# A change to a kernel

A Trainium2 kernel in raw Bass. Each change is traced through the code before it is run; then its result is given, and at the end why.

## The inputs

From the reference program:

~~~python
D_MODEL = 1024
BATCH = 1
SEQ = 512
DEPTH = 2
DEC_BATCH = 8
DEC_SEQ = 1
PAST_LEN = 1024
PAGE_SIZE = 128
N_A_LAYERS = DEPTH // 2
N_B_LAYERS = DEPTH - N_A_LAYERS
A_HEADS = 8
A_DK = D_MODEL // A_HEADS
A_DV = D_MODEL // A_HEADS
CONV_W = 4
CHUNK = 64
A_QKV = 2 * A_HEADS * A_DK + A_HEADS * A_DV
A_IN = A_QKV + A_HEADS * A_DV + 2 * A_HEADS
B_HEADS = 16
B_KV_HEADS = 4
B_HD = D_MODEL // B_HEADS
B_GROUP = B_HEADS // B_KV_HEADS
WINDOW = 128
BLOCK = 128
ROT_DIM = B_HD // 4
ROPE_THETA = 500000.0
D_FF = 2816
N_EXPERTS = 8
TOP_K = 2
D_FF_EXPERT = 1024
N_DENSE = (DEPTH + 1) // 2
N_MOE = DEPTH // 2
EPS = 1e-6
kernel_name = "yoco_gdn_swa_sink_moe_step"
~~~

The reference program's inputs, by name, type and shape:

~~~text
x_prompt: float32 [1, 512, 1024]
x_sample: float32 [8, 1, 1024]
state_conv: float32 [1, 8, 3, 3072]
state_delta: float32 [1, 8, 8, 128, 128]
cache_k_win: float32 [8, 128, 4, 64]
cache_v_win: float32 [8, 128, 4, 64]
a_norm: float32 [1, 1024]
a_w_in: float32 [1, 1024, 4112]
a_conv_w: float32 [1, 4, 3072]
a_A_log: float32 [1, 8]
a_dt_bias: float32 [1, 8]
a_o_norm: float32 [1, 128]
a_w_out: float32 [1, 1024, 1024]
kv_norm: float32 [1024]
w_kv: float32 [1024, 512]
k_norm: float32 [64]
b_norm: float32 [1, 1024]
b_w_q: float32 [1, 1024, 1024]
b_q_norm: float32 [1, 64]
b_sinks: float32 [1, 16]
b_w_o: float32 [1, 1024, 1024]
ffn_norm: float32 [2, 1024]
dense_w_gu: float32 [1, 1024, 5632]
dense_w_down: float32 [1, 2816, 1024]
moe_router: float32 [1, 1024, 8]
moe_router_b: float32 [1, 8]
moe_w_gu: float32 [1, 8, 1024, 2048]
moe_w_down: float32 [1, 8, 1024, 1024]
~~~

## The kernel

This version passes the check below. Parts that the changes do not touch are left out, as marked.

~~~python
from contextlib import ExitStack
import numpy as np
import concourse.bass as bass
from concourse import mybir
F32 = mybir.dt.float32
F32R = mybir.dt.float32r
I32 = mybir.dt.int32
ALU = mybir.AluOpType
ACT = mybir.ActivationFunctionType
AX = mybir.AxisListType.X
ds = bass.ds
D = 1024
KT = D // 128
TP, TS = 512, 8
NT = TP + TS
# ... lines 16 to 19 left out
NCH = TP // C
FF = 2816
NFF = FF // 128
NE, FE = 8, 1024
SLOTS = 160
BASE = 128
OVER = SLOTS - BASE
FAR = 65536
ROUNDS = -(-NT // SLOTS)
BH, BKV, HD = 16, 4, 64
# ... lines 30 to 35 left out
CI, CONE, CU, CHALFEYE = (128 * i for i in range(4))
# ... lines 37 to 47 left out
CFIRST = CHEAD + 16
CPAIR = CFIRST + (NCH + 1) * NE
# ... lines 50 to 57 stand in the diff
NVEC = 43
def constants():
# ... lines 60 to 65 left out
    at = i % 64
# ... lines 67 to 97 left out
    t[:, CPAIR:CPAIR + 2] = i[:, None] % BH // 8 == np.arange(2)[None, :]
    t[:TS, CLIVE] = 1.0
# ... lines 100 to 106 stand in the diff
        self.eng, self.sem, self.base, self.k = eng, sem, base, 0
    def link(self, ins):
# ... lines 109 to 116 left out
    return [ctx.enter_context(nc.sbuf_tensor(f"{name}_{part}", [128, KT, NT], F32R)) for part in ("hi", "lo")]
def placed(nc, name, shape, dt, at):
    return nc.alloc_sbuf_tensor_at(name, shape, dt, offset=at)
# ... lines 120 to 122 left out
    def sb(name, shape, dt=F32):
        c.base[name] = -(-nc.sbuf_base // 32) * 32
        return ctx.enter_context(nc.sbuf_tensor(name, shape, dt))
    c.sem = lambda name: nc.alloc_semaphore(name=name)
# ... lines 127 to 132 left out
    c.scratch = sb("scratch", [128, 2, NT])
    c.pair = sb("pair", [128, 2, NT])
    c.P = ctx.enter_context(nc.psum_tensor("P", [128, 8, 512], F32))
# ... lines 136 to 139 left out
def cols(c, at, n=128):
    return c.cst[:, at:at + n] if at < NEARLY else c.late[:, at - NEARLY:at - NEARLY + n]
# ... lines 142 to 145 left out
def load_chunk(c, sp, number, s, src, wait=True):
# ... lines 147 to 158 left out
    else:
        dst = c.w_raw[:, s, 0:k_tiles * width].rearrange("p (k f) -> p k f", k=k_tiles)
        half = k_tiles // 2
        parts = [(dst[:, 0:half], src[:, 0:half]), (dst[:, half:], src[:, half:])]
    for to, of in parts:
# ... lines 164 to 173 left out
class Stream:
# ... lines 175 to 178 left out
    def piece(self, g, raw, *split):
# ... lines 180 to 182 left out
        to = lambda ap: ap.rearrange("p (k i g d) -> p k i g d", k=KT, i=2, g=2)[:, :, :, g]
# ... lines 184 to 186 left out
    def start(self, c, sp, wait=True):
# ... lines 188 to 195 left out
    def split_hi(self, nc, c, act, i, j):
        full = 16 * self.parts
        act.wait_ge(c.raw_loaded[j % 2], i * full + (16 * self.base + full * (j // 2 + 1)))
        for g in range(self.pieces):
            raw, hi = self.piece(g, c.w_raw[:, j % 2], c.w_hi[:, j % 2])
            ins = nc.scalar.activation(hi, raw, ACT.Copy)
        ins.then_inc(c.hi_done, 1)
    def split_lo(self, nc, c, dve, i, j):
        dve.wait_ge(c.hi_done, self.number(i, j) + 1)
        for g in range(self.pieces):
            raw, hi, lo = self.piece(g, c.w_raw[:, j % 2], c.w_hi[:, j % 2], c.w_lo[:, j % 2])
            ins = nc.vector.tensor_tensor(lo, raw, hi.bitcast(F32), ALU.subtract)
        ins.then_inc(c.lo_done, 1)
def over(eng, n, body):
# ... lines 210 to 264 left out
def load_phase(nc, c, io, L, st):
    xt, rows, crow, srow, junk = L.x_tokens, L.vector_rows, L.conv_rows, L.state_rows, L.square_junk
# ... lines 267 to 270 left out
    ab_cleared, L.ab_loaded = c.sem("gate_cleared"), c.sem("gate_loaded")
    ident = cols(c, CI)
# ... lines 273 to 371 left out
    sem = lambda s: c.sem(f"in_{s}")
# ... lines 373 to 520 left out
        ins = three_products(nc, out, w_hi[:, k], w_lo[:, k], c.x_hi[:, k], c.x_lo[:, k], k == 0, k == KT - 1)
    return ins
LEVELS = (2, 4, 8, 16, 32)
HL = AH // 2
# ... lines 525 to 528 left out
        self.at = {who: 0 for who in steps}
    def done(self, ins, who, i, *steps):
        for step in steps:
# ... lines 532 to 538 left out
def delta_phase(nc, c, io, L, sp_next, early, split):
# ... lines 540 to 553 left out
    sem = lambda s: c.sem(f"delta_{s}")
# ... lines 555 to 560 left out
    L.s_stored, L.stored = s_stored, stored
    gates_pe, gates_dve = sem("gates_pe"), sem("gates_dve")
    ident, ones = cols(c, CI), cols(c, CONE)
    both = (0, 1)
    bank = lambda g, b: c.P[:, 4 * g + b].rearrange("p (h x) -> p h x", h=HL)
    half = lambda g, b, i: c.P[:, 4 * g + b, 256 * i:256 * i + 256].rearrange("p (h x) -> p h x", h=HL)
# ... lines 567 to 581 left out
    S = L.s_state
# ... lines 583 to 597 left out
    with nc.Block() as block:
# ... lines 599 to 618 left out
        def _(pool):
# ... lines 620 to 667 left out
                    chain[g].done(nc.gpsimd.tensor_tensor(big("S", g, n + 1), big("S", g, n), per_head(small("e_last", g, n)), ALU.mult),
                                  "pool", n, "S_dec")
# ... lines 670 to 691 left out
            for n in range(NCH):
                more, last = n + 1 < NCH, n == NCH - 1
# ... lines 694 to 729 left out
        def _(pe):
# ... lines 731 to 738 left out
            def blocks(to, lhs, rhs):
# ... lines 740 to 776 left out
            def first(g, n):
# ... lines 778 to 914 left out
            for n in range(NCH):
                more, last = n + 1 < NCH, n == NCH - 1
# ... lines 917 to 989 left out
        def _(act):
# ... lines 991 to 1084 left out
            for n in range(NCH):
                more, last = n + 1 < NCH, n == NCH - 1
# ... lines 1087 to 1132 left out
        def _(dve):
# ... lines 1134 to 1167 left out
            def first(g, n):
# ... lines 1169 to 1233 left out
            def sample_pads():
                dve.wait_ge(s_cleared, 3)
                for i, part in enumerate((1, 0)):
                    to = pads[i].rearrange("p (h b) j -> p h (b j)", b=TS)[:, :, ::TS + 1]
# ... lines 1238 to 1290 left out
            for n in range(NCH):
                more, last = n + 1 < NCH, n == NCH - 1
# ... lines 1293 to 1377 left out
        self.nc, self.c, self.st = nc, c, st
# ... lines 1379 to 1464 left out
def gate_up_tensor(nc, c, pe, number, at, ready, gate_read, up_read, j, norm=None):
# ... lines 1466 to 1478 left out
def dense_phase(nc, c, io, inward, st_gu, st_down, sp_next, L, onward, nxt, sems):
# ... lines 1480 to 1482 left out
    with nc.Block() as block:
# ... lines 1484 to 1500 left out
        def _(pe):
# ... lines 1502 to 1509 left out
            def down(i, last):
# ... lines 1511 to 1597 left out
class ExpertChunks:
    def __init__(self, c, raw, hi, lo):
        self.raw, self.hi, self.lo = raw, hi, lo
# ... lines 1601 to 1609 left out
        self.at = {what: m for m, what in enumerate(order)}
    def source(self, io, m):
        kind, e, q = self.order[m]
        if kind == "down":
            return io["moe_w_down"][0][e][q * 128:(q + 1) * 128]
        half = slice(0, FE) if kind == "gate" else slice(FE, 2 * FE)
# ... lines 1616 to 1620 left out
    def split_hi(self, nc, act, r, m):
# ... lines 1622 to 1624 left out
        nc.scalar.activation(self.hi[m % 6], self.raw[s], ACT.Copy).then_inc(self.hi_done, 1)
    def split_lo(self, nc, dve, r, m):
        dve.wait_ge(self.hi_done, r * self.n + (m + 1))
        dve.wait_ge(self.used, r * self.n + (m + 3))
        nc.vector.tensor_tensor(self.lo[m % 6], self.raw[m % len(self.raw)], self.hi[m % 6].bitcast(F32),
                                ALU.subtract).then_inc(self.lo_done, 1)
    def wait_used(self, eng, r, m):
        eng.wait_ge(self.used, r * self.n + (m + 9))
# ... lines 1633 to 1639 stand in the diff
     counted, slots_ready, g_diff, g_exp, picked, indexed, index_ready, rel_ready) = (sem(s) for s in
        ("h_turned", "h_copied", "h_squared", "gained", "logits_ready", "ms_ready", "root_ready", "rstd_ready", "hs_ready",
         "hs_stored", "own", "chosen_ready", "counted", "slots_ready", "g_diff", "g_exp", "picked", "indexed", "index_ready",
         "rel_ready"))
    (round_open, passed, x_turned, x_scaled, xo_done, x_hi_done, x_lo_done, sg_done, f_done, f_turned, f_hi_done, f_lo_done,
     fo_done, y_act, y_dve, near_in, summed, stored) = (sem(s) for s in
        ("round_open", "passed", "x_turned", "x_scaled", "xo_done", "x_hi_done", "x_lo_done", "sg_done", "f_done", "f_turned",
         "f_hi_done", "f_lo_done", "fo_done", "y_act", "y_dve", "near_in", "summed", "stored"))
# ... lines 1648 to 1654 stand in the diff
    y_stored = [sem("y_stored0"), sem("y_stored1")]
    far_in = [sem(f"far_in{n}") for n in range(NCH + 1)]
    NB = NCH + 1
    blocks = [(n, 128 if n < NCH else TS) for n in range(NB)]
# ... lines 1659 to 1671 left out
    xr_over = [x_lo[0:OVER, (2 + e) * D:(3 + e) * D] for e in range(2)]
    x_f = c.pair[:].rearrange("p a t -> p (a t)")[:, 0:D]
    near = [x_lo[:, n * D:(n + 1) * D] for n in range(NCH)] + [x_f[0:TS]]
# ... lines 1675 to 1683 stand in the diff
    of_group = lambda b: c.P[b * OVER:(b + 1) * OVER, 6, 0:256]
    place_bank = (4, 0, 2, 6, 4)
    wide = lambda bank: c.P[:, bank:bank + 2]
    flat2 = lambda ap: ap.rearrange("p (b f) -> p b f", b=2)
    gain = c.vec[:, VF + 8:VF + 8 + KT].unsqueeze(2)
    ident = cols(c, CI)
    n_tiles = KT
    lg, one, two, cand, tmp, chosen, past, comb, slots, kept, rel = (L.r_work[:, i] for i in range(11))
# ... lines 1692 to 1698 left out
    with nc.Block() as block:
        @block.sync
        def _(sp):
            st.rest(c, sp)
            bound = sp.alloc_register("sp_rounds")
            with sp.Fori(0, bound) as r:
                sp.sem_inc(round_open, 1)
                def store_y(e):
                    done = y_stored[e % 2]
                    sp.wait_ge(y_act, r * (NE - 1) + (e + 1))
                    sp.sem_inc(passed, 1)
                    sp.wait_ge(y_dve, r * (NE - 1) + (e + 1))
                    sp.sem_inc(passed, 1)
                    base = r * (NE * SLOTS) + e * SLOTS
                    sp.dma_start(ys[ds(base, BASE)], y_rows[e % 2][:, 0:D]).then_inc(done, 16)
                    for b in range(4):
                        sp.dma_start(ys[ds(base + BASE, OVER), b * 256:(b + 1) * 256],
                                     y_rows[e % 2][b * OVER:(b + 1) * OVER, D:D + 256]).then_inc(done, 16)
# ... lines 1717 to 1724 left out
                for n, rows in blocks:
                    sp.wait_ge(summed, r * NB + (n + 1))
                    sp.sem_inc(passed, 1)
                    to = io["y_prompt"][0, n * 128:(n + 1) * 128] if n < NCH else io["y_sample"].rearrange("b s d -> (b s) d")
# ... lines 1729 to 1734 left out
        def _(pool):
            pool.wait_ge(hs_stored, 16 * NB)
            bound = pool.alloc_register("pool_rounds")
            with pool.Fori(0, bound) as r:
# ... lines 1739 to 1749 left out
                def read_table():
                    of_slot = slot_tokens[ds(r * (NE * SLOTS), NE * SLOTS)].rearrange("(e s) w -> s e w", e=NE)
                    pool.wait_ge(table_out, r * (32 * NB) + 32 * NB)
                    pool.sem_inc(passed, 1)
                    pool.dma_start(L.index[:, 2:NE], of_slot[0:BASE, 2:NE, 0], allow_slow_non_contiguous=True).then_inc(table_in, 16)
                    pool.dma_start(L.index[0:OVER, NE + 2:2 * NE], of_slot[BASE:SLOTS, 2:NE, 0], allow_slow_non_contiguous=True).then_inc(table_in, 16)
                    pool.wait_ge(table_in, r * 32 + 32)
                    pool.sem_inc(passed, 1)
                for e in range(2):
                    pool.wait_ge(index_ready, r * 4 + (2 * e + 1))
                    pool.sem_inc(passed, 1)
                    gather_x(e)
                    pool.wait_ge(index_ready, r * 4 + (2 * e + 2))
                    pool.sem_inc(passed, 1)
                    gather_over(e)
                pool.wait_ge(slots_ready, 1)
                for row_of in (L.lo_row, L.hi_row):
                    for n, rows in blocks:
                        pool.indirect_dma_start(out=slot_tokens[:, :],
# ... lines 1769 to 1781 stand in the diff
                    gather_x(e)
                    gather_over(e)
                pool.wait_ge(xo_turned, r * NE + NE)
                pool.sem_inc(passed, 1)
                for done, n, past_ones in ((y_stored[0], 320, 240), (y_stored[1], 240, 240)):
                    pool.wait_ge(done, r * n + past_ones)
                    pool.sem_inc(passed, 1)
# ... lines 1789 to 1791 left out
                pool.sem_inc(passed, 1)
                for n, rows in blocks:
                    gather_y(far[n], L.hi_row, n, rows, far_in[n])
                for n, rows in blocks:
                    pool.wait_ge(far_in[n], r * 16 + 16)
                    pool.sem_inc(passed, 1)
                pool.wait_ge(near_in, r * (16 * NB) + 16 * NB)
                pool.sem_inc(passed, 1)
                load_bound(pool, bound)
        @block.tensor
        def _(pe):
            pe.sem_inc(w.used, 8)
# ... lines 1804 to 1814 left out
            def turn_and_score(g):
# ... lines 1816 to 1818 left out
                for n, rows in blocks:
                    to = c.P[:, 4, n * 128:(n + 1) * 128] if n < NCH else c.P[0:rows, 5, 0:128]
# ... lines 1821 to 1839 left out
            def index(e, bank, picks):
                pe.wait_ge(picked, picks)
                for first, many, to in ((0, BASE, bank), (BASE, OVER, bank - 1)):
                    for n, rows in blocks:
                        ins = pe.matmul(c.P[0:many, to, 0:2], L.pick_hi[0:rows, e, n, first:first + many],
                                        L.token_hi[0:rows, n], start=(n == 0), stop=(n == NCH))
                    ins.then_inc(indexed, 1)
            index(0, 5, 1)
            bound = pe.alloc_register("pe_rounds")
            with pe.Fori(0, bound) as r:
# ... lines 1850 to 1869 left out
                def products(kind, e, p, bank, over, at, hi, lo, extra):
                    pair = (2 * p, 2 * p + 1)
# ... lines 1872 to 1895 left out
                    else:
                        more(False)
                        base(True)
# ... lines 1899 to 1907 stand in the diff
                            ins = pe.matmul(c.P[b * OVER:(b + 1) * OVER, over, 0:256], fo[:, t % 2, t // 2 * OVER:(t // 2 + 1) * OVER],
# ... lines 1909 to 1915 stand in the diff
                                ins = pe.matmul(c.P[:, bank + b], a[:, t], x[:, b * 512:(b + 1) * 512],
                                                start=False, stop=(t == KT - 1 and a is lo))
                            if b:
# ... lines 1919 to 1924 stand in the diff
                        for y, done in ((last_over_hi, over_hi_done), (last_over_lo, over_lo_done)):
                            if n == 0:
                                pe.wait_ge(done, r * 4 + 4)
                            pe.matmul(c.P[0:rows, place_bank[n] + b], spread_over[:, n * 128:n * 128 + rows], y[:, at],
# ... lines 1929 to 1938 left out
                def down(e, p, bank, over, hi, lo, fo):
# ... lines 1940 to 1943 left out
                for e in range(NE):
# ... lines 1945 to 1960 left out
                    for p in range(4):
                        for _ in project("up", e, p, 2, 256):
                            if p == 0:
                                pe.wait_ge(sg_done, r * NE + (e + 1))
                        if p == 1 and e < NE - 1:
# ... lines 1966 to 1971 stand in the diff
                        for p in range(4):
                            for _ in down(e - 1, p, 4, 7, L.f_hi, L.f_lo, fo_t):
# ... lines 1974 to 1987 stand in the diff
                pe.sem_inc(passed, 1)
# ... lines 1989 to 1992 left out
                for n in range(2, NB):
                    if n == NCH:
                        pe.wait_ge(summed, r * NB + 1)
                        pe.sem_inc(passed, 1)
# ... lines 1997 to 2001 left out
        def _(act):
# ... lines 2003 to 2035 left out
            with act.Fori(0, bound) as r:
# ... lines 2037 to 2039 left out
                def high_first(at, n):
                    act.wait_ge(x_scaled, r * (NE + 1) + n)
                    nc.scalar.activation(xg_hi[0][:, at], of_k(x_f)[:, at], ACT.Copy).then_inc(x_hi_done, 1)
                def high_f(e, bank, to):
                    act.wait_ge(f_turned, r * NE + (e + 1))
                    nc.scalar.activation(to.rearrange("p (b t) s -> p b (t s)", b=2), wide(bank), ACT.Copy).then_inc(f_hi_done, 1)
# ... lines 2046 to 2050 left out
                for m in range(w.n):
                    kind, e, q = w.order[m]
# ... lines 2053 to 2058 left out
                    if kind == "down" and q == KT - 1 and e < NE - 1:
# ... lines 2060 to 2062 left out
                        nc.scalar.activation(y_rows[e % 2][:, 0:512], c.P[:, 4], ACT.Copy).then_inc(y_act, 1)
                    if kind == "down" and q == KT - 1 and e == NE - 1:
                        act.wait_ge(over_cleared, r + 1)
                        act.wait_ge(last_over, r + 1)
                        for b in range(4):
                            nc.scalar.activation(diagonal(last_over_hi, b), of_group(b), ACT.Copy).then_inc(over_hi_done, 1)
                        act.wait_ge(last_bank, r + 1)
                        nc.scalar.activation(last_y_hi[:, 0:512], c.P[:, 2], ACT.Copy).then_inc(last_hi, 1)
                        w.wait_used(act, r, m)
                        nc.scalar.activation(last_y_hi[:, 512:D], c.P[:, 3], ACT.Copy).then_inc(last_hi, 1)
                    if m + AHEAD < w.n:
                        w.split_hi(nc, act, r, m + AHEAD)
                    if (kind, q) == ("gate", 3) and e:
# ... lines 2076 to 2081 stand in the diff
        @block.vector
        def _(dve):
            chain = Chain(dve, own)
            tt = lambda to, a, b, op: chain.link(nc.vector.tensor_tensor(to, a, b, op))
            ts = lambda to, a, s0, s1, *ops: chain.link(nc.vector.tensor_scalar(to, a, s0, s1, *ops))
            stt = lambda to, a, s, b, o0, o1: chain.link(nc.vector.scalar_tensor_tensor(to, a, s, b, o0, o1))
# ... lines 2088 to 2092 left out
            nc.vector.tensor_tensor(L.router[:], L.router[:], gain.broadcast_to([128, KT, NE]), ALU.mult).then_inc(gained, 1)
# ... lines 2094 to 2133 left out
            dve.sem_inc(chosen_ready, 1)
# ... lines 2135 to 2137 left out
            dve.sem_inc(chosen_ready, 1)
            nc.vector.tensor_tensor(g2, m2, m1, ALU.subtract).then_inc(g_diff, 1)
            count = c.P[:, 7, 0:NB * NE]
            dve.wait_ge(counted, 1)
            tt(flat(slots), count, cols(c, CFIRST, NB * NE), ALU.add)
            ts(flat(cand), count, float(SLOTS), None, ALU.is_gt)
            for r in range(2, ROUNDS):
                stt(flat(cand), count, float(SLOTS * r), flat(cand), ALU.is_gt, ALU.add)
# ... lines 2146 to 2152 stand in the diff
                                        rel[:, :, e:e + 1].broadcast_to(shape), ALU.is_equal).then_inc(picked, 1)
            def take_index(e, bank, done):
                dve.wait_ge(indexed, done)
                nc.vector.tensor_copy(L.index[:, e:e + 1], c.P[:, bank, 0:1]).then_inc(index_ready, 1)
                dve.wait_ge(indexed, done + 1)
                nc.vector.tensor_copy(L.index[0:OVER, NE + e:NE + e + 1], c.P[0:OVER, bank - 1, 0:1]).then_inc(index_ready, 1)
# ... lines 2159 to 2177 left out
            dve.wait_ge(hs_ready, NB)
            dve.wait_ge(slots_ready, 1)
            nc.vector.tensor_copy(left, L.rounds[:])
# ... lines 2181 to 2216 stand in the diff
                    nc.vector.scalar_tensor_tensor(L.h_tok[0:rows, n], near[n][0:rows], g_lo[0:rows, n:n + 1], L.h_tok[0:rows, n],
                                                   ALU.mult, ALU.add).then_inc(near_added, 1)
                def add_far(n, rows):
                    dve.wait_ge(far_in[n], r * 16 + 16)
                    dve.wait_ge(near_added, r * NB + (n + 1))
                    nc.vector.scalar_tensor_tensor(L.h_tok[0:rows, n], far[n], g_hi[0:rows, n:n + 1], L.h_tok[0:rows, n],
                                                   ALU.mult, ALU.add).then_inc(far_added, 1)
                def add_last(n, rows):
                    dve.wait_ge(placed_rows, r * NB + (n + 1))
                    dve.wait_ge(far_added, r * NB + (n + 1))
# ... lines 2227 to 2230 left out
                def low_x(e):
                    dve.wait_ge(x_turned, r * (2 * NE) + (2 * e + 2))
                    nc.vector.tensor_tensor(of_k(x_f), wide(0).rearrange("p b (k s) -> p (b k) s", k=4),
                                            gain.broadcast_to([128, KT, BASE]), ALU.mult).then_inc(x_scaled, 1)
                    over_x(e)
                def over_x(e):
                    dve.wait_ge(xo_turned, r * NE + (e + 1))
                    nc.vector.tensor_tensor(L.xo[:, e % 2], c.P[:, 7, 256:512].rearrange("p (k s) -> p k s", k=KT),
                                            gain.broadcast_to([128, KT, OVER]), ALU.mult).then_inc(xo_done, 1)
# ... lines 2240 to 2243 left out
                def low_f(e, bank, over, hi, lo, fo):
                    dve.wait_ge(f_hi_done, r * NE + (e + 1))
                    rows = lambda ap: ap.rearrange("p (b t) s -> p b (t s)", b=2)
                    nc.vector.tensor_tensor(rows(lo), wide(bank), rows(hi.bitcast(F32)), ALU.subtract).then_inc(f_lo_done, 1)
                    nc.vector.tensor_copy(fo, c.P[:, over, 256:512]).then_inc(fo_done, 1)
# ... lines 2249 to 2269 left out
                for m in range(w.n):
                    kind, e, q = w.order[m]
# ... lines 2272 to 2285 left out
                    if (kind, q) == ("gate", 4) and e:
                        low_f(e - 1, 4, 7, L.f_hi[:], L.f_lo[:], fo_t.rearrange("p u s -> p (u s)"))
                    if kind == "up" and e < NE - 1:
                        if q == 3:
# ... lines 2290 to 2304 stand in the diff
                for b in range(4):
                    dve.wait_ge(over_hi_done, r * 4 + (b + 1))
# ... lines 2307 to 2313 left out
                for n in range(NB):
                    if n + 1 < NB:
                        add_far(*blocks[n + 1])
                    add_last(*blocks[n])
                dve.wait_ge(indexed, r * 4 + 4)
# ... lines 2319 to 2325 stand in the diff
AUX = ("k_sum0", "k_sum1", "cache0", "cache1", "v", "k_turn0", "k_turn1", "q0", "k_rows", "q1", "q2", "q3", "q4", "q5", "q6", "q7")
AUX_AT = {(2, 0): "k_sum0", (2, 1): "k_sum1", (3, 0): "cache0", (3, 1): "cache1", (4, 0): "v", (4, 1): "k_turn0", (5, 0): "k_turn1",
# ... lines 2328 to 2341 left out
def score(nc, c, pe, L, i):
    blk, j, _ = place_of(i)
    keys = 128 * tiles_of(i)
    to = score_bank(c, i)
# ... lines 2346 to 2355 left out
        self.nc, self.c, self.L = nc, c, L
# ... lines 2357 to 2367 left out
        nc, L = self.nc, self.L
# ... lines 2369 to 2385 left out
def project_phase(nc, c, io, inward, other, st_kv, st_q, nxt, sp_next, L):
    sem = lambda s: c.sem(f"kvq_{s}")
# ... lines 2388 to 2390 left out
    L.sinks_ready, L.cache_stored, L.v_in, L.r_in = sem("sinks_ready"), sem("cache_stored"), v_in, small_in
    L.weights = Weights(nc, c, L)
    L.turned_q = turned
    L.scored, mask_ready, L.one_q, blank = sem("scored"), sem("mask_ready"), sem("one_q"), sem("blank")
# ... lines 2395 to 2404 left out
    ident = cols(c, CI)
# ... lines 2406 to 2685 left out
def attend_parts(nc, c, L):
    sem = lambda s: c.sem(f"attend_{s}")
# ... lines 2688 to 2696 left out
    at, blocks = place_of, tiles_of
    keys = lambda i: 128 * blocks(i)
    half = lambda g: slice(g * HD, g * HD + HD)
    out = lambda u: c.P[:, 6 + u % 2].rearrange("p (t q) -> p t q", t=GQ)
    x_at = lambda u: (slice(None), slice(4 * (u % 2), 4 * (u % 2) + 4), slice(u // 2 * 128, u // 2 * 128 + 128))
    ident = cols(c, CI)
    kT, pT, new_pT, p, st = L.k_turned, L.old_probs_t, L.new_probs_t, L.one_probs, L.one_stat
# ... lines 2704 to 2707 left out
    def on_tensor(pe):
# ... lines 2709 to 2761 left out
        def one_turn_back():
            pe.wait_ge(one_picked, 1)
            pe.transpose(a[:, 0:128], p[:, 0:128], ident).then_inc(one_ready, 1)
# ... lines 2765 to 2773 left out
    def on_scalar(act):
        def take_turned(i):
            act.wait_ge(turned, i + 1)
            if i >= 2:
                act.wait_ge(valued, i - 1)
            nc.scalar.activation(L.probs_t[:, i % 2, 0], c.P[:, 4], ACT.Copy).then_inc(placed_act, 1)
        def high(u):
            act.wait_ge(valued, 2 * u + 2)
            nc.scalar.activation(c.x_hi[x_at(u)], out(u), ACT.Copy).then_inc(out_hi, 1)
# ... lines 2783 to 2786 left out
        def one_copy():
            act.wait_ge(one_ready, 2)
            nc.scalar.activation(pT[:].rearrange("p (b w) -> p b w", b=2)[:, :, 0:128].rearrange("p b (c r) -> p b c r", c=4)[:, :, :, 0:BH],
                                 a[:, 0:128].rearrange("p (c b h) -> p b c h", c=4, b=2), ACT.Copy).then_inc(one_copied, 1)
            nc.scalar.activation(new_pT[0:TS], b2[0:TS, 0:128], ACT.Copy).then_inc(one_copied, 1)
        def one_high():
            act.wait_ge(one_ready, 4)
            for g in range(2):
# ... lines 2795 to 2805 stand in the diff
                high(i // 2 - 1)
# ... lines 2807 to 2868 left out
def decoder_step(nc, io):
# ... lines 2870 to 2875 left out
    down = io["dense_w_down"][0].rearrange("(s k p) n -> s p k n", s=2, p=128)
    s_down = Stream(s_gu.end, 2 * KT, lambda i, j: down[j, :, :, ds(i * 128, 128)])
# ... lines 2878 to 2881 left out
    s_o = Stream(s_q.end, 4, lambda i, j: [w_o[g][:, :, :, ds(i * 512 + j * 256, 256)] for g in range(2)], parts=4)
# ... lines 2883 to 2889 stand in the diff
        L = Layer()
        def alloc(ctx, tag="", **shapes):
            return [ctx.enter_context(nc.sbuf_tensor(name + tag, shape, F32R if name.endswith(("_hi", "_lo")) else F32))
                    for name, shape in shapes.items()]
        nothing = lambda sp: None
        with ExitStack() as layer_a:
# ... lines 2896 to 2933 left out
            with ExitStack() as ctx:
# ... lines 2935 to 2944 left out
                over = [placed(nc, f"over_{w}", [128, n, 512], F32, c.base[w])
                        for w, n in (("w_hi", 8), ("w_lo", 8), ("scratch", 2), ("pair", 2))]
                w_hi, w_lo, scratch, pair = ([b[:, i] for i in range(n)] for b, n in zip(over, (8, 8, 2, 2)))
# ... lines 2948 to 2989 left out
        L.router, L.r_bias = alloc(whole, router=[128, KT, NE], r_bias=[128, NE])
        cosg_at = -(-nc.sbuf_base // 32) * 32
        L.cosg, L.rotg = alloc(whole, cosg=[128, NT], rotg=[128, 128])
# ... lines 2993 to 3007 left out
        with ExitStack() as ctx:
# ... lines 3009 to 3031 left out
            (L.raw_more, L.more_hi, L.more_lo, L.h_tok, L.hs, L.xo, L.f_hi, L.f_lo, L.pick_hi, L.token_hi, L.r_work, L.r_stat,
             L.r_sum, L.table) = alloc(
                 ctx, "_moe", raw_more=[128, 2, CHUNK], more_hi=[128, CHUNK], more_lo=[128, CHUNK], h_tok=[128, NCH + 1, D],
                 hs=[128, NCH + 1, D], xo=[128, 2, KT, OVER], f_hi=[128, FE // 128, BASE],
                 f_lo=[128, FE // 128, BASE], pick_hi=[128, 2, NCH + 1, SLOTS], token_hi=[128, NCH + 1, 2], r_work=[128, 11, NCH + 1, NE],
                 r_stat=[128, 9, NCH + 1], r_sum=[128, NCH + 1, KT], table=[128, 1])
            L.token_ids = placed(nc, "token_ids", [128, NCH + 1, WIDE], I32, cosg_at)
# ... lines 3039 to 3045 stand in the diff
        "moe_w_gu", "moe_w_down", "constants"]
_OUTS = [("y_prompt", (1, TP, D)), ("y_sample", (TS, 1, D)), ("new_conv_prompt", (1, 1, 3, NQKV * 128)),
# ... lines 3048 to 3051 left out
def kernel(**inputs):
# ... lines 3053 to 3056 left out
    arrays, io = {}, {}
    given = {**inputs, **constants()}
    for name in _INS:
        a = _np.ascontiguousarray(given[name])
        arrays[f"in_{name}_dram"] = a
        io[name] = nc.dram_tensor(f"in_{name}_dram", a.shape, F32, kind="ExternalInput").ap()
    for i, (name, shape) in enumerate(_OUTS):
        io[name] = nc.dram_tensor(f"out_{i}_dram", shape, F32, kind="ExternalOutput").ap()
# ... lines 3065 to 3067 left out
~~~

## The check

Each version is built for the chip and then run in the instruction-level simulator with its race detector on. The run must end, and the outputs must be finite and agree with the reference within bounds. A version can fail by a data race, a semaphore race, a deadlock, NaN or inf, wrong values, a read of memory that it has not written, or a refusal by the build. The simulator fills memory that was never written with NaN and refuses most reads of bytes that still belong to an earlier tile.

## Change 1, to the kernel above

~~~diff
--- before.py
+++ after.py
@@ -50,8 +50,7 @@
 CLIVE = CPAIR + 2
 CIOTA = CLIVE + 1
 CTOK = CIOTA + SLOTS
-COVER = CTOK + NCH + 1
-NCST = COVER + 1
+NCST = CTOK + NCH + 1
 CLEVEL = NCST
 NALL = CLEVEL + 6 * 64
 VA, VKV, VB, VF, VO, VK, VQ = 0, 8, 16, 24, 40, 41, 42
@@ -100,7 +99,6 @@
     t[:, CFIRST:CFIRST + (NCH + 1) * NE] = np.tile(SLOTS * np.arange(NE) - 1, NCH + 1)[None, :]
     t[:, CIOTA:CIOTA + SLOTS] = np.arange(SLOTS)[None, :]
     t[:, CTOK:CTOK + NCH + 1] = i[:, None] + 128 * np.arange(NCH + 1)[None, :]
-    t[:, COVER] = BASE + i % OVER
     return {"constants": t}
 class Chain:
     def __init__(self, eng, sem, base=0):
@@ -1633,7 +1631,8 @@
     def last(self, kind, e):
         return self.at[kind, e, KT - 1]
 AHEAD = 5
-def out_and_expert_phase(nc, c, io, L, st, xs, ys, slot_tokens, rel_table):
+NEAR_AT = [("up", NE - 1, 4), ("down", NE - 2, 1), ("down", NE - 1, 4), ("down", NE - 1, 5), ("down", NE - 1, 6)]
+def out_and_expert_phase(nc, c, io, L, st, xs, ys, slot_tokens):
     sem = lambda s: c.sem(f"moe_{s}")
     b_ready, added = sem("b_ready"), sem("added")
     (h_turned, h_copied, h_squared, gained, logits_ready, ms_ready, root_ready, rstd_ready, hs_ready, hs_stored, own, chosen_ready,
@@ -1648,7 +1647,7 @@
     x_loaded = [sem("x_loaded0"), sem("x_loaded1")]
     xo_loaded, xo_turned = [sem("xo_loaded0"), sem("xo_loaded1")], sem("xo_turned")
     table_out, table_in = sem("table_out"), sem("table_in")
-    rel_now, rel_out, rel_in, spread_done = sem("rel_now"), sem("rel_out"), sem("rel_in"), sem("spread_done")
+    last_picked, last_turned, spread_done = sem("last_picked"), sem("last_turned"), sem("spread_done")
     last_bank, last_over, over_cleared, over_hi_done, over_lo_done, last_hi, last_lo, placed_rows = (sem(s) for s in
         ("last_bank", "last_over", "over_cleared", "over_hi_done", "over_lo_done", "last_hi", "last_lo", "placed_rows"))
     gate_step, near_added, far_added = sem("gate_step"), sem("near_added"), sem("far_added")
@@ -1675,9 +1674,9 @@
     far = [L.hs[0:rows, n] for n, rows in blocks]
     fo_t = c.scratch[:].rearrange("p a t -> p (a t)")[:, 0:256].rearrange("p (u s) -> p u s", u=2)
     of_k = lambda ap: ap.rearrange("p (k s) -> p k s", k=KT)
-    flat_pick = lambda e: L.pick_hi[:, e].rearrange("p n s -> p (n s)")[:, 0:NT]
-    spread_base, spread_over = flat_pick(1), flat_pick(0)
-    rel_rows = c.scratch[:].rearrange("p a t -> p (a t)")[:, 256:256 + NB * 128]
+    picks = L.pick_hi[:].rearrange("p e n s -> p (e n s)")
+    pick_last = picks[:, 0:NB * 256].rearrange("p (n s) -> p n s", n=NB)
+    spread_base, spread_over = picks[:, 0:NT], picks[:, NT:2 * NT]
     last_y_hi, last_y_lo = (xg[part][1].rearrange("p k s -> p (k s)") for part in range(2))
     last_over_hi, last_over_lo = (part[:].rearrange("p k s -> p (k s)") for part in (L.f_hi, L.f_lo))
     diagonal = lambda ap, b: ap[b * OVER:(b + 1) * OVER, b * 256:(b + 1) * 256]
@@ -1769,13 +1768,6 @@
                                                 out_offset=bass.IndirectOffsetOnAxis(ap=row_of[0:rows, n:n + 1], axis=0),
                                                 in_=L.token_ids[0:rows, n], in_offset=None).then_inc(table_out, 16)
                 read_table()
-                pool.wait_ge(rel_now, r + 1)
-                pool.sem_inc(passed, 1)
-                pool.dma_start(rel_table.rearrange("o (n p) -> p (o n)", p=128), rel[:, :, NE - 1],
-                               allow_slow_non_contiguous=True).then_inc(rel_out, 16)
-                pool.wait_ge(rel_out, r * 16 + 16)
-                pool.sem_inc(passed, 1)
-                pool.dma_start(rel_rows, rel_table.broadcast_to([128, NB * 128])).then_inc(rel_in, 16)
                 for e in range(2, NE):
                     pool.wait_ge(xo_turned, r * NE + (e - 1))
                     pool.sem_inc(passed, 1)
@@ -1899,9 +1891,9 @@
                         yield
                 def project(kind, e, p, bank, at):
                     return products(kind, e, p, bank, 6, at, xg_hi[e % 2], xg_lo[e % 2], lambda t: L.xo[:, e % 2, t])
-                def last_pair(bank, over, hi, lo, fo):
-                    pair = (KT - 2, KT - 1)
-                    for t in pair:
+                def last_half(bank, over, hi, lo, fo):
+                    half = range(KT // 2, KT)
+                    for t in half:
                         m = w.at["down", NE - 1, t]
                         pe.wait_ge(w.lo_done, r * w.n + (m + 1))
                         for b in range(4):
@@ -1909,7 +1901,7 @@
                                             w.raw[m % 8][:, b * 256:(b + 1) * 256], start=False, stop=(t == KT - 1))
                     ins.then_inc(last_over, 1)
                     for b in range(2):
-                        for t in pair:
+                        for t in half:
                             m = w.at["down", NE - 1, t]
                             w_hi, w_lo = w.hi[m % 6], w.lo[m % 6]
                             for a, x in ((hi, w_hi), (hi, w_lo), (lo, w_hi)):
@@ -1919,6 +1911,13 @@
                                 ins.then_inc(w.used, 1)
                         if b == 0:
                             ins.then_inc(last_bank, 1)
+                def turn_last():
+                    pe.wait_ge(last_picked, r + 1)
+                    for n, rows in blocks:
+                        for first, bank, at in ((0, 0, 256), (128, 1, 384)):
+                            to = c.P[:, bank, n * 128:(n + 1) * 128] if n < NCH else c.P[:, 7, at:at + rows]
+                            ins = pe.transpose(to, pick_last[0:rows, n, first:first + 128].bitcast(F32), ident[0:rows, 0:rows])
+                    ins.then_inc(last_turned, 1)
                 def place_over(n, rows):
                     for b in range(2):
                         at = slice(b * 512, (b + 1) * 512)
@@ -1966,6 +1965,9 @@
                             if e:
                                 pe.wait_ge(fo_done, r * NE + e)
                             turn_x(e + 1)
+                        if p == 1 and e == NE - 1:
+                            pe.wait_ge(fo_done, r * NE + e)
+                            turn_last()
                     if e:
                         pe.wait_ge(f_lo_done, r * NE + e)
                         pe.wait_ge(fo_done, r * NE + e)
@@ -1974,14 +1976,15 @@
                                 if p == 0 and e < NE - 1:
                                     pe.wait_ge(xo_done, r * NE + (e + 2))
                             if e == NE - 1 and p == 1:
+                                pe.wait_ge(spread_done, r + 1)
                                 turn_f(e, 0, 6)
                 pe.wait_ge(f_lo_done, r * NE + NE)
                 pe.wait_ge(fo_done, r * NE + NE)
                 last = (2, 6, xg_hi[0], xg_lo[0], L.xo[:, 0].rearrange("p k s -> p (k s)").rearrange("p (u s) -> p u s", u=2))
-                for p in range(3):
+                for p in range(2):
                     for _ in down(NE - 1, p, *last):
                         pass
-                last_pair(*last)
+                last_half(*last)
                 pe.wait_ge(y_act, r * (NE - 1) + (NE - 1))
                 pe.wait_ge(y_dve, r * (NE - 1) + (NE - 1))
                 pe.wait_ge(spread_done, r + 1)
@@ -2076,6 +2079,12 @@
                         high_f(e - 1, 4, L.f_hi[:])
                     if (kind, q) == ("up", 3) and e < NE - 1:
                         high_x(e + 1)
+                    if (kind, e, q) == ("up", NE - 1, 5):
+                        act.wait_ge(last_turned, r + 1)
+                        for to, bank, at in ((spread_base, 0, 256), (spread_over, 1, 384)):
+                            nc.scalar.activation(to[:, 0:TP], c.P[:, bank], ACT.Copy)
+                            ins = nc.scalar.activation(to[:, TP:NT], c.P[:, 7, at:at + TS], ACT.Copy)
+                        ins.then_inc(spread_done, 1)
                     if (kind, e, q) == ("down", NE - 2, 3):
                         high_f(NE - 1, 0, xg_hi[0])
                 load_bound(act, bound)
@@ -2146,7 +2155,6 @@
             stt(slots, cand, float(SLOTS * (NE - 1)), slots, ALU.mult, ALU.add)
             stt(tmp, chosen, float(FAR), slots, ALU.mult, ALU.add)
             stt(flat(rel), flat(tmp), -float(FAR + 1), cols(c, CFIRST, NB * NE), ALU.add, ALU.subtract)
-            dve.sem_inc(rel_now, 1)
             def pick(e):
                 shape = [128, NB, SLOTS]
                 nc.vector.tensor_tensor(L.pick_hi[:, e % 2], cols(c, CIOTA, SLOTS).unsqueeze(1).broadcast_to(shape),
@@ -2181,36 +2189,44 @@
             bound = dve.alloc_register("dve_rounds")
             with dve.Fori(0, bound) as r:
                 GATE_STEPS = 15
-                def gates():
-                    count = 0
-                    def step(ins):
-                        nonlocal count
-                        count += 1
-                        ins.then_inc(gate_step, 1)
-                        dve.wait_ge(gate_step, r * GATE_STEPS + count)
-                    two_in = lambda to, a, b, op: step(nc.vector.tensor_tensor(to, a, b, op))
+                gate_count = 0
+                def step(ins):
+                    nonlocal gate_count
+                    gate_count += 1
+                    ins.then_inc(gate_step, 1)
+                    dve.wait_ge(gate_step, r * GATE_STEPS + gate_count)
+                two_in = lambda to, a, b, op: step(nc.vector.tensor_tensor(to, a, b, op))
+                def share_gates():
                     dve.wait_ge(g_exp, 1)
                     step(nc.vector.tensor_scalar(m1, g2, 1.0, None, ALU.add))
                     step(nc.vector.reciprocal(m1, m1))
                     two_in(m2, g2, m1, ALU.mult)
                     two_in(lg, one, per_e(m1), ALU.mult)
                     two_in(cand, two, per_e(m2), ALU.mult)
+                def gates_of_rows():
                     two_in(comb, lg, cand, ALU.add)
                     two_in(cand, tmp, per_e(hi_slot), ALU.is_equal)
                     two_in(lg, chosen, cand, ALU.subtract)
                     two_in(lg, lg, comb, ALU.mult)
                     two_in(cand, cand, comb, ALU.mult)
+                def gates_in_last_round():
                     step(nc.vector.tensor_reduce(g_lo, lg, AX, ALU.add))
                     step(nc.vector.tensor_reduce(g_hi, cand, AX, ALU.add))
                     step(nc.vector.tensor_scalar(is_last, left, 1.0, None, ALU.is_equal))
                     step(nc.vector.tensor_scalar(g_lo, g_lo, is_last, None, ALU.mult))
                     step(nc.vector.tensor_scalar(g_hi, g_hi, is_last, None, ALU.mult))
-                    assert count == GATE_STEPS
-                def spread():
-                    dve.wait_ge(rel_in, r * 16 + 16)
-                    nc.vector.tensor_scalar(spread_base, rel_rows[:, 0:NT], cols(c, CTOK, 1), None, ALU.is_equal)
-                    nc.vector.tensor_scalar(spread_over, rel_rows[:, 0:NT], cols(c, COVER, 1), None, ALU.is_equal)\
-                        .then_inc(spread_done, 1)
+                def pick_last_base():
+                    shape = [128, NB, 128]
+                    nc.vector.tensor_tensor(pick_last[:, :, 0:128], cols(c, CIOTA, 128).unsqueeze(1).broadcast_to(shape),
+                                            rel[:, :, NE - 1:NE].broadcast_to(shape), ALU.is_equal)
+                def pick_last_over():
+                    shape = [128, NB, OVER]
+                    for b in range(4):
+                        at = 128 + b * OVER
+                        ins = nc.vector.tensor_tensor(pick_last[:, :, at:at + OVER],
+                                                      cols(c, CIOTA + BASE, OVER).unsqueeze(1).broadcast_to(shape),
+                                                      rel[:, :, NE - 1:NE].broadcast_to(shape), ALU.is_equal)
+                    ins.then_inc(last_picked, 1)
                 def add_near(n, rows):
                     if n == 0:
                         dve.wait_ge(near_in, r * (16 * NB) + 16 * NB)
@@ -2290,15 +2306,21 @@
                             low_x(e + 1)
                         if q == 4:
                             lower_x(e + 1)
-                    if (kind, e, q) == ("gate", 2, 5):
-                        spread()
-                    if (kind, e, q) == ("gate", 3, 5):
-                        gates()
-                    if (kind, e, q) == ("down", NE - 2, KT - 1):
+                    if (kind, e, q) == ("up", 2, 6):
+                        share_gates()
+                    if (kind, e, q) == ("up", 3, 6):
+                        gates_of_rows()
+                    if (kind, e, q) == ("up", 4, 6):
+                        gates_in_last_round()
+                    if (kind, e, q) == ("up", 5, 6):
+                        pick_last_base()
+                    if (kind, e, q) == ("up", 6, 6):
+                        pick_last_over()
+                    if (kind, e, q) == ("down", NE - 1, 3):
                         nc.vector.memset(last_over_hi.bitcast(F32), 0.0)
                         nc.vector.memset(last_over_lo.bitcast(F32), 0.0).then_inc(over_cleared, 1)
-                    if (kind, e) == ("down", NE - 2) and q < NB:
-                        add_near(*blocks[q])
+                    if (kind, e, q) in NEAR_AT:
+                        add_near(*blocks[NEAR_AT.index((kind, e, q))])
                     if (kind, e, q) == ("down", NE - 2, 4):
                         low_f(NE - 1, 0, 6, xg_hi[0], xg_lo[0], L.xo[:, 0].rearrange("p k s -> p (k s)"))
                 add_far(*blocks[0])
@@ -2319,7 +2341,6 @@
                 nc.vector.tensor_scalar(left, left, -1.0, None, ALU.add)
                 nc.vector.tensor_scalar(flat(rel), flat(rel), -float(NE * SLOTS), None, ALU.add).then_inc(rel_ready, 1)
                 dve.wait_ge(rel_ready, r + 1)
-                dve.sem_inc(rel_now, 1)
                 pick(0)
                 take_index(0, 5, r * 4 + 5)
                 load_bound(dve, bound)
@@ -2795,11 +2816,11 @@
                 nc.scalar.activation(by_tile(c.x_hi, g), of_one(g), ACT.Copy).then_inc(one_hi, 1)
         one_weigh()
         for i in range(N):
+            take_turned(i)
             if i + 2 < N:
                 weights.weigh(act, i + 2)
             if i == 3:
                 one_high()
-            take_turned(i)
             if i == 0:
                 one_copy()
             if i >= 3 and i % 2:
@@ -2883,7 +2904,6 @@
     xs = nc.dram_tensor("token_rows", [NT, D], F32).ap()
     ys = nc.dram_tensor("expert_out", [ROUNDS * NE * SLOTS, D], F32).ap()
     slot_tokens = nc.dram_tensor("slot_tokens", [ROUNDS * NE * SLOTS, WIDE], I32).ap()
-    rel_table = nc.dram_tensor("rel_table", [1, (NCH + 1) * 128], F32).ap()
     with ExitStack() as whole:
         c = shared_buffers(nc, whole)
         before = nc.snapshot_sems()
@@ -3039,7 +3059,7 @@
             L.rounds = ctx.enter_context(nc.sbuf_tensor("rounds", [128, 1], I32))
             L.index = ctx.enter_context(nc.sbuf_tensor("index", [128, 2 * NE], I32))
             L.lo_row, L.hi_row = (ctx.enter_context(nc.sbuf_tensor(f"{x}_row", [128, NCH + 1], I32)) for x in ("lo", "hi"))
-            out_and_expert_phase(nc, c, io, L, s_o, xs, ys, slot_tokens, rel_table)
+            out_and_expert_phase(nc, c, io, L, s_o, xs, ys, slot_tokens)
 _INS = ["x_prompt", "x_sample", "state_conv", "state_delta", "cache_k_win", "cache_v_win", "a_norm", "a_w_in",
         "a_conv_w", "a_A_log", "a_dt_bias", "a_o_norm", "a_w_out", "kv_norm", "w_kv", "k_norm", "b_norm", "b_w_q",
         "b_q_norm", "b_sinks", "b_w_o", "ffn_norm", "dense_w_gu", "dense_w_down", "moe_router", "moe_router_b",
~~~

### Trace

1. The hunks in order.
 - Constants drop `COVER`, so `NCST` shrinks by one.
 - `NEAR_AT` is added and the `rel_table` argument goes.
 - Semaphores `rel_now`, `rel_out`, `rel_in` go; `last_picked`, `last_turned` come.
 - `pick_last`, `spread_base`, `spread_over` become views of `picks`, the flattened `L.pick_hi`; `rel_rows` goes.
 - Pool loses the DRAM round trip.
 - Tensor: `last_half` replaces `last_pair`; `turn_last` writes banks 0, 1, 7; new waits.
 - Scalar copies banks 0, 1, 7 into the spread matrices.
 - Vector: gates are split, picks added, the `over_cleared` memsets and `add_near` moved.
 - Attention: `take_turned(i)` moves before `weigh(i + 2)`.
 - The DRAM table goes.

2. Constants. `t[:, COVER]` and its only printed reader leave together. `CLEVEL = NCST` follows by name. Do the replicated overflow rows keep their value? Four blocks at 128 + 32b each compare `rel` with CIOTA 128..159, so turned partition 32b + j stands for slot 128 + j, which is the old `BASE + i % OVER`. It holds.

3. View sizes. `pick_hi` has 2·5·160 = 1600 elements per partition. `pick_last` takes 5·256 = 1280, the spreads 0:520 and 520:1040. Column 128 + b·32 + 32 reaches 256 at b = 3. All 256 columns of each block are written before `last_picked`, since the last instruction of `pick_last_over` carries it after the base pick in the same Vector queue. No unwritten byte is read.

4. Transposes. For n < 4, input [128, 128] gives [128, 128] at columns 128n of bank 0 or 1. For n = 4, input [8, 128] gives [128, 8] at bank 7, columns 256:264 and 384:392. Scalar then writes columns 0:512 and 512:520, so token 128n + i lands at its own column. The copies overwrite `pick_last`, but wait on `last_turned`, attached to the last transpose, and matmuls complete in program order. The values match the old comparison.

5. Do banks 0 and 1 have a live user at `up` p = 1, e = 7? The normal user at that place is `turn_x(e + 1)`. PE has waited `sg_done >= 8r + 8` at p = 0, and x of expert 7 was scaled before its projections. The later `turn_f(7, 0, 6)` writes banks 0 and 1 after `spread_done >= r + 1`. Those two banks close.

6. Bank 7 before the transposes: `fo_done >= 8r + 7` says that Vector has copied columns 256:512 for expert 6. The `xo_done` wait for e = 6 was `8r + 8`. So earlier readers of the upper half are finished.

7. Bank 7 after the transposes. Scalar reads `c.P[:, 7, at:at + TS]` at ("up", 7, 5). After `up`, PE runs `down(e - 1, p, 4, 7, ...)` with over bank 7; these overflow sums go to `[b * OVER:(b + 1) * OVER, 7, 0:256]`, in all four quadrants. Is something between them? For e < 7, the p = 0 yield holds `pe.wait_ge(xo_done, r * NE + (e + 2))`, exactly a hold until the reader of bank 7's other half is done. For e = 7 that condition is false, and `spread_done` is waited only after the p = 1 loop has issued.

8. Could the weight splits order it indirectly? AHEAD is 5. Scalar at m = ("up", 7, 5) first issues `split_hi(m + 5)`, which is ("down", 6, 2), and only then the spread copies. ("down", 6, 3) is split after them. So p = 1's products of chunk 3 are ordered through `hi_done` and `lo_done`. But p = 0 needs chunks 0 and 1, whose `hi_done` increments come before the copies in the Scalar queue. `f_lo_done >= 8r + 7` and `fo_done >= 8r + 7` are met around gate 7. No printed wait of p = 0 follows the spread copies.

9. Bytes differ (columns 0:256 against 256:264 and 384:392), but the Trainium skill's PSUM page says that TensorE writing and ScalarE reading one bank and quadrant at once is a collision, disjoint columns included. By time, PE still has `up` p = 3 and the base of p = 0 to run, perhaps several microseconds, against one split and four copies on Scalar. So an actual overlap is not certain; the missing order is. The body of `products` and of `down` is partly left out; a wait there naming a later Scalar event could close this, yet none is printed.

10. `last_half`. Chunks 4..7 of `down` 7 sit together: four hi/lo slots out of six, raw out of eight. `split_lo` of chunk 7 needs `used` through chunk 1, and p = 0, 1 have given that. Four `used` increments come in the b = 1 pass, one per t, so the count stays whole. `stop` at t = 7 and `last_bank` after b = 0 are kept. No cycle.

11. Gates: 5 + 5 + 5 = 15 steps, equal to `GATE_STEPS`; each step waits for its own count. They end at ("up", 4, 6), before the first `add_near` at ("up", 7, 4). `near_added` still rises in n order. The Pool lines that load `near` are left out, so whether `near_in` can be complete so early is not settled; the old place, ("down", 6, 0), lies only a few chunks later, and no Y store of expert 6 falls between.

12. Memsets of `f_hi` and `f_lo` at ("down", 7, 3): down 6 must be finished reading. The later position only makes that safer, and Scalar waits `over_cleared` at chunk 7, which Vector reaches without that Scalar work.

13. Attention: `take_turned(i)` needs `turned` i + 1, which rests on `weigh(i)`, issued two trips before, and `valued` i − 1, older still. Neither needs `weigh(i + 2)` by the printed lines. No cycle is visible.

14. Weighing: layout, values, counts and slots hold. The one place left open is bank 7, where expert 6's first overflow products write while Scalar's two 8-column copies have no order with them. The neighbouring `xo_done` wait shows the same pairing held apart for every other expert. The forecast is a bank race, with the chance that left-out waits or timing cover it.

Verdict before the run: it fails with a data race (chance of passing: 42 in 100).

### Result

The version failed with a data race.

~~~text
PsumBankConflict: PSUM bank conflict (core 0): PE WRITE(P) and the earlier Activation READ(P) both use PSUM bank 7, partitions 0-31, and nothing orders them: the earlier instruction is Activation instruction #891 and engine PE is only synchronized with Activation instructions through #886.
Prior Instruction I-16100 : ACT Activation out=[dt.float32r@pick_hi_moe_set+1032:[[1600, 128], [1, 8]]] in=[dt.float32@P_set+3968:[[4096, 128], [1, 8]], 0, 1, 0] func=ActivationFunctionType.Copy  update:S[moe_spread_done]++1
Current Instruction I-14637 :  PE Matmult wait:S[moe_lo_done]>=R[PE_tmp_14618] out=[dt.float32@P_set+3584:[[4096, 32], [1, 256]]] in=[dt.float32@raw_more_moe_set:[[4096, 128], [1, 256]], dt.float32@scratch_set:[[1040, 128], [1, 32]]] start_tensor_calc=True stop_tensor_calc=False tile_size=(128, 32) tile_position=(0, 0) 
~~~

## Trying a fix

Steps 7 to 9 found this: I-16100, the last `spread_over` copy, reads bank 7, while I-14637 starts expert 6's first overflow product there. Tensor knows Activation through #886, not #891. The `spread_done` wait must precede the p = 0 products.

~~~diff
--- before.py
+++ after.py
@@ -1972,4 +1972,6 @@
                         pe.wait_ge(f_lo_done, r * NE + e)
                         pe.wait_ge(fo_done, r * NE + e)
+                        if e == NE - 1:
+                            pe.wait_ge(spread_done, r + 1)
                         for p in range(4):
                             for _ in down(e - 1, p, 4, 7, L.f_hi, L.f_lo, fo_t):
@@ -1977,5 +1979,4 @@
                                     pe.wait_ge(xo_done, r * NE + (e + 2))
                             if e == NE - 1 and p == 1:
-                                pe.wait_ge(spread_done, r + 1)
                                 turn_f(e, 0, 6)
                 pe.wait_ge(f_lo_done, r * NE + NE)
~~~

Every bank 7 write of `down(6)` now follows the four spread copies, and `turn_f` on banks 0 and 1 stays behind the same wait. No cycle shows: before the copies Scalar needs `last_turned` and the split of down chunk 2, whose slot depends only on `up` chunks already issued. The count stays `r + 1`. What remains is a later fault in `last_half`, the early `add_near` or the moved memsets, which the first stop may have hidden. Chance of passing: 85 in 100.

The patched version passed the check.

The pass confirms that the earlier `spread_done` wait orders the bank 7 pair and brings no deadlock in the simulator; the patched version was not run on a chip. The patch cures the fault. It gives up the overlap of the copies with p = 0's bank 4 and 5 products, which needed no such wait. Another candidate is a `spread_done` wait at the p = 0 yield, where the `xo_done` wait is skipped; the lines that would show where that yield falls are left out, and it was not run. The try's claim about chunk 2's slot rests on left-out lines too.

## Why change 1 failed

The deciding rule is in the Trainium skill's PSUM page: two engines on one bank and 32-partition quadrant need an order, whatever the columns.

Before the change, Vector built both spread matrices in SBUF from `rel_rows`. No Scalar read of bank 7 stood at this place, so skipping the `xo_done` wait at e = 7 left nothing open there.

On a chip an overlap in time would raise `PSUM_COLLISION` and mostly give the reader wrong data. Whether the two meet in time was not run.

The trace in hindsight. The forecast was right. Step 7 decided it, by asking what stands between the bank 7 copies and the overflow products at e = 7. Step 8 showed that the weight splits order only later products, and the message agrees. Step 8 took the chunk order after ("up", 7, 7) from left-out lines, and step 9 guessed the timing. The result settles the doubt about an unseen wait in `products` or `down`: none orders this pair. The doubt in step 11 about `near_in`, and steps 10, 12 and 13, concern lines that the patched version keeps unchanged, and it passed the check; no run tested those hunks alone.

To carry over. When a change borrows spare columns of a PSUM bank for a new transpose, find the other accesses anywhere in that bank and quadrant, Tensor's own included, before and after, and check that each is ordered against the new write and its reader, where the engines differ, in every iteration, also in one where the usual wait is skipped.
